# A change to a kernel

A Trainium2 kernel in raw Bass. Each change is traced through the code before it is run; then its result is given, and at the end why.

## The inputs

From the reference program:

~~~python
D_MODEL = 1024
BATCH = 1
SEQ = 512
DEPTH = 2
CHUNK = 64
RMS_EPS = 1e-6
S5_WIDTH = 512
S5_GROUP_CH = 16
S5_GROUPS = S5_WIDTH // S5_GROUP_CH
S5_STATE = 64
ML_HEADS = 4
ML_HEAD_DIM = 128
ML_WIDTH = ML_HEADS * ML_HEAD_DIM
ML_CONV = 4
AB_IN = S5_WIDTH + 3 * ML_WIDTH
AB_OUT = S5_WIDTH + ML_WIDTH
SWA_Q_HEADS = 16
SWA_KV_HEADS = 2
SWA_GROUP = SWA_Q_HEADS // SWA_KV_HEADS
SWA_HEAD_DIM = 64
SWA_WINDOW = 128
SWA_WIN_CHUNKS = SWA_WINDOW // CHUNK
SWA_QKV = (SWA_Q_HEADS + 2 * SWA_KV_HEADS) * SWA_HEAD_DIM
N_REL_BUCKETS = 32
REL_MAX_DIST = 128
D_FF = 2816
FFN_CONV = 3
N_EVEN = (DEPTH + 1) // 2
N_ODD = DEPTH // 2
kernel_name = 'hybrid_s5_mlstm_swa_convffn'
~~~

The reference program's inputs, by name, type and shape:

~~~text
x: float32 [1, 512, 1024]
rel_bias: float32 [32, 16]
norm_mix_g: float32 [2, 1024]
norm_ffn_g: float32 [2, 1024]
norm_final_g: float32 [1024]
ffn_w_up: float32 [2, 1024, 5632]
ffn_conv_w: float32 [2, 3, 2816]
ffn_conv_b: float32 [2, 2816]
ffn_w_down: float32 [2, 2816, 1024]
ab_w_in: float32 [1, 1024, 2048]
s5_log_dt: float32 [1, 32]
s5_a_re: float32 [1, 32, 64]
s5_a_im: float32 [1, 32, 64]
s5_b_re: float32 [1, 32, 64, 16]
s5_b_im: float32 [1, 32, 64, 16]
s5_c_re: float32 [1, 32, 16, 64]
s5_c_im: float32 [1, 32, 16, 64]
s5_d: float32 [1, 512]
s5_w_glu: float32 [1, 512, 512]
ml_conv_w: float32 [1, 4, 512]
ml_conv_b: float32 [1, 512]
ml_w_q: float32 [1, 4, 128, 128]
ml_w_k: float32 [1, 4, 128, 128]
ml_w_gates: float32 [1, 1536, 8]
ml_b_gates: float32 [1, 8]
ml_norm_g: float32 [1, 512]
ab_w_out: float32 [1, 1024, 1024]
swa_w_qkv: float32 [1, 1024, 1280]
swa_b_qkv: float32 [1, 1280]
swa_sinks: float32 [1, 16]
swa_w_o: float32 [1, 1024, 1024]
~~~

## The kernel

This version passes the check below. Parts that the changes do not touch are left out, as marked.

~~~python
from contextlib import ExitStack
import numpy as np
import concourse.bass as bass
from concourse import mybir
P = 128
SEQ = 512
DM = 1024
KB = DM // P
D_FF = 2816
FJ = D_FF // P
HEADS = 4
SB = SEQ // P
GROUPS, GCH, STATE = 32, 16, 64
# ... lines 14 to 30 left out
T_UP = [27, 113]
T_DN = [T_UP[0] + 2 * FJ, T_UP[1] + 2 * FJ]
T_QKV = T_DN[0] + 3 * KB
NQKV = 10
# ... lines 35 to 37 left out
O_IN, O_QK, O_O, O_GLU, O_OUT = 0, 12, 16, 20, 24
O_UP = [32, 102]
O_DN = [O_UP[0] + 2 * FJ, O_UP[1] + 2 * FJ]
O_QKV = O_DN[0] + KB
O_WO = O_QKV + NQKV
assert O_WO + KB == O_UP[1]
RAWS, RING = 2, 4
IN_BANK = (0, 1, 2, 3, 4, 5, 6, 0, 1, 2, 3, 0, 1, 2, 3, 0, 1, 2, 3, 0)
COLS = {}
def _col(name, n):
    COLS[name] = (sum(w for _, w in COLS.values()), n)
for _n, _w in (("g_mix0", KB), ("g_ffn0", KB), ("g_mix1", KB), ("g_ffn1", KB), ("g_fin", KB),
               ("fw0", 4 * FJ), ("fw1", 4 * FJ), ("mlw", 4 * HEADS), ("mlb", HEADS), ("mlg", HEADS),
               ("bqkv", NQKV), ("sink", QH // 2), ("bgate", 1), ("ddiag", GROUPS),
               ("ldt", PAIRS), ("are", PAIRS), ("aim", PAIRS), ("wg", 12 * 8), ("selg", 8)):
    _col(_n, _w)
NCOL = sum(w for _, w in COLS.values())
OUT_TILES = [T_YA, T_YA, T_YA + 1, T_YA + 1] + [T_OUT + k for k in range(4)]
OUT_SPLITS = [None, T_YA + RING, None, T_YA + 1 + RING] + [T_OUT + k + RING for k in range(4)]
WO_TILES = [T_WO + m for m in range(KB)]
WO_SPLITS = [T_WO + m + RING for m in range(KB)]
ITEMS = 2 * KB
# ... lines 60 to 67 stand in the diff
    def __init__(self, sem):
        self.sem, self.n, self.i, self.per = sem, 0, None, 0
    def up(self, ins):
        ins.then_inc(self.sem, 1)
# ... lines 72 to 74 left out
    def enter(self, i, per):
        self.i, self.per, self.base = i, per, self.n
    def leave(self, iters):
        assert self.n - self.base == self.per, (self.n - self.base, self.per)
        self.i, self.n = None, self.base + self.per * iters
def build(nc, wstream, xT, params, bc, consts, band, outT, u_scratch):
# ... lines 81 to 83 left out
    def sem(name):
        return ctx.enter_context(nc.semaphore(name))
    top = [nc.sbuf_base + (-nc.sbuf_base) % 64]
    def at(name, shape, offset, dt=f32):
        return nc.alloc_sbuf_tensor_at(name, shape, dt, offset=offset)
# ... lines 89 to 94 left out
    raw = sb("raw", [P, RAWS, 8 * P])
    whi = sb("whi", [P, RING, 8 * P], f32r)
    wlo = sb("wlo", [P, RING, 8 * P], f32r)
    xn_at = top[0]
    xhi = sb("xhi", [P, KB, SEQ], f32r)
    xlo = sb("xlo", [P, KB, SEQ], f32r)
# ... lines 101 to 103 left out
    mean_w = sb("mean_w", [P, P])
    rstd = sb("rstd", [P, SEQ])
    sq = sb("sq", [P, 2, SEQ])
    ssum_at = top[0]
    ssum = sb("ssum", [P, SEQ])
    warm = sb("warm", [P, 1])
    prm = sb("prm", [P, NCOL + 1])
    def col(name, j=0, parts=P):
        o = COLS[name][0] + j
        return prm[0:parts, o:o + 1]
    def cols(name, parts=P):
        o, n = COLS[name]
        return prm[0:parts, o:o + n]
    base = top[0]
# ... lines 118 to 127 left out
    ahi, alo, gpad, cbuf, sbuf, vbuf, abuf = plan(
# ... lines 129 to 146 left out
    xin = at("xin", [P, KB, SEQ], m1_at)
# ... lines 148 to 163 left out
    ebuf = at("ebuf", [P, SB, SEQ], xn_at + 8 * 2048)
    nmrow = at("nmrow", [HEADS, 2, SEQ], ssum_at - 4096)
    qk2, aj2 = plan(("qk2", [P, 2 * PAIRS, SUP], f32), ("aj2", [P, 2 * PAIRS, SUP], f32), start=ssum_at)
    tail = sigo_at + 8192 + size([P, 2, PAIRS, NCH + 1]) + 2048
    bcp, xpad, cacc, xcf, ptmp, sm, qq, acol = plan(
        ("bcp", [P, 4, PAIRS * GCH], f32), ("xpad", [P, 3 + SEQ], f32), ("cacc", [P, SEQ], f32),
        ("xcf", [P, SEQ], f32), ("ptmp", [P, 4, 256], f32), ("sm", [P, 40, PAIRS], f32),
        ("qq", [P, 2, SUP, PAIRS], f32), ("acol", [P, SB, HEADS], f32), start=tail)
    pt_at = tail + 4096 + 2112 + 2 * 2048
    rtmp = at("rtmp", [P, 2, 2, PAIRS, GCH], tail + 4096 + 2112)
    lf = at("lf", [HEADS, SEQ], tail + 4096)
    st1 = at("st1", [P, 2 * PAIRS, SUP], pt_at)
    st2 = at("st2", [P, 2 * PAIRS, SUP], pt_at + 1024)
    fre, fim = ff[:, 0, :, :], ff[:, 1, :, :]
    gre, gim = gg[:, 0, :, :], gg[:, 1, :, :]
    (aq, akd, avT, vwin, bandsb, sbuf2, pbuf, ptb, ohi, olo, st) = plan(
        ("aq", [P, 8, SEQ], f32), ("akd", [P, 2, WIN + SEQ], f32), ("avT", [P, WIN + SEQ], f32),
        ("vwin", [P, NC, P], f32), ("bandsb", [P, 8, P], f32), ("sbuf2", [P, 2, 4, KW], f32),
# ... lines 182 to 195 stand in the diff
    mean_done, rstd_done, rms_done = sem("mean_done"), sem("rstd_done"), sem("rms_done")
    xhi_done, xlo_done = sem("xhi_done"), sem("xlo_done")
    dve_step, act_step, pool_step = sem("dve_step"), sem("act_step"), sem("pool_step")
    conv_done, silu_done, a_done, ahi_done, alo_done = (sem(n) for n in (
        "conv_done", "silu_done", "a_done", "ahi_done", "alo_done"))
# ... lines 201 to 206 left out
    dt_done, g_built, lam_sq = sem("dt_done"), sem("g_built"), sem("lam_sq")
# ... lines 208 to 227 left out
    kt_copied, kt_ready = sem("kt_copied"), sem("kt_ready")
    kdup_in = sem("kdup_in")
    qkv_done, vwin_ready, vwin_copied = sem("qkv_done"), sem("vwin_ready"), sem("vwin_copied")
    asc_ready, asc_read, asc_done, aexp_done, anorm_done, apt_ready, apt_copied, ao_ready = (sem(n) for n in (
# ... lines 232 to 239 stand in the diff
            eng.wait_ge(tile_used, t[1] * t[2] + used_count(t[0]))
        elif t == T_QK:
            eng.wait_ge(qk_ready, 8)
        elif t in (T_GLU, T_GLU + 1):
            eng.wait_ge(glu_ready, 2 * (t - T_GLU + 1))
        else:
            eng.wait_ge(tile_used, used_count(t))
# ... lines 247 to 257 stand in the diff
            sp.dma_start(raw[:, s, :], wstream[t]).then_inc(raw_in[s], 16)
        def loads(t0, t1):
            with sp.Fori(t0 // 2, t1 // 2) as r:
                need0, need1 = sp.snap(r * 2 - 1), sp.snap(r * 2)
                sp.wait_ge(lo_done, need0)
# ... lines 263 to 269 stand in the diff
        sp.wait_ge(out_freed, 4)
        sp.dma_start(u_scratch.rearrange("m p s c -> p m (s c)"), uperm[:, :, :]).then_inc(u_saved, 16)
        load(9, 1, 8)
        sp.wait_ge(u_saved, 16)
        for s in range(CH):
            src = u_scratch.rearrange("m (g i) s c -> i (m g) s c", i=GCH)[:, :, CH - 1 - s, :]
            sp.dma_start(uc[s * GCH:(s + 1) * GCH, :, :], src).then_inc(u_back, 16)
        for t in range(10, 20):
            load(t, t % RAWS, t - 1)
        sp.wait_ge(k_final, 1)
        sp.wait_ge(toep_clear, 1)
        for t in range(CH):
            sp.dma_start(toep[(CH - 1 - t) * GCH:P, t, :, :],
# ... lines 283 to 285 left out
        sp.wait_ge(yb_done, HEADS)
        sp.wait_ge(galo_done, 4)
        sp.dma_start(h[:, :, :], xT).then_inc(x_back, 16)
        load(22, 0, 21)
        load(T_OUT, 1, T_OUT - 1)
        loads(T_OUT + 1, T_QKV + 5)
        sp.wait_ge(tile_used, used_count(T_DN[0] + 3 * KB - 1))
        sp.dma_start(bandsb[:, :, :], band).then_inc(band_in, 16)
        loads(T_QKV + 5, T_QKV + 7)
        sp.wait_ge(qkv_done, 1)
        sp.dma_start(akd[AHD:P, 0, WIN:], akd[0:AHD, 0, WIN:]).then_inc(kdup_in, 16)
# ... lines 297 to 309 stand in the diff
        G = nc.gpsimd
        def do(ins):
            steps.up(ins)
        def settle():
            pool.wait_ge(pool_step, steps.value())
        G.memset(ones[:, :], 1.0)
        G.memset(prm[:, NCOL:NCOL + 1], EPS)
        G.memset(mean_w[:, :], 1.0 / DM).then_inc(consts_set, 1)
        G.memset(xpad[:, 0:3], 0.0)
        G.memset(xs[:, :, :, 0:1], 0.0).then_inc(pads_set, 1)
# ... lines 320 to 322 left out
        def add_square(n, m):
            pool.wait_ge(sq_done, n + 1)
            if m == 0:
                pool.wait_ge(mean_done, n // KB)
                G.tensor_copy(ssum[:, :], sq[:, m % 2, :]).then_inc(acc_done, 1)
            else:
                pool.wait_ge(acc_done, n)
                G.tensor_tensor(ssum[:, :], ssum[:, :], sq[:, m % 2, :], ALU.add).then_inc(acc_done, 1)
        pool.wait_ge(params_in, 16)
# ... lines 332 to 362 left out
        G.tensor_tensor(den, Tt[:, 0, :], Tt[:, 1, :], ALU.add).then_inc(lam_sq, 1)
        pool.wait_ge(dt_done, 1)
# ... lines 365 to 404 left out
        def g_step(s, src, br, bi, last=None):
# ... lines 406 to 410 left out
            steps.up(ins) if last is None else ins.then_inc(last, 1)
# ... lines 412 to 434 left out
        G.tensor_scalar(neg, neg, -1.0, None, ALU.mult).then_inc(g_built, 1)
        pool.wait_ge(mean_done, 1)
# ... lines 437 to 447 left out
        G.tensor_scalar(i2[:, 0, :, :], i2[:, 1, :, :], -1.0, None, ALU.mult).then_inc(prep_done, 1)
# ... lines 449 to 478 left out
        G.memset(xs[:, 0, :, 0:1], 0.0).then_inc(scan_done, 1)
        sum_squares(1)
        sum_squares(2)
        for w in range(2 * NC):
            p4 = pbuf[:, w % 4, :, 0:KW - 1]
            pool.wait_ge(asum_inv, w + 1)
            G.tensor_tensor(p4, p4, st[:, w % 4, 2, :].unsqueeze(2).to_broadcast([P, 4, P]),
                            ALU.mult).then_inc(anorm_done, 1)
# ... lines 487 to 496 stand in the diff
        A = nc.scalar.activation
        def split_hi(t, i=0, per=0):
            act.wait_ge(raw_in[t % RAWS], i * (8 * per) + 16 * (t // RAWS + 1))
            if t >= RING:
                wait_tile_used(act, (t - RING, i, per) if per else t - RING)
            A(whi[:, t % RING, :], raw[:, t % RAWS, :], ACT.Copy).then_inc(hi_done, 1)
        def square(src, n, slot, i=0, per=0):
# ... lines 504 to 524 stand in the diff
        root_mean_square(0)
        for t in range(1, 12):
            if 4 <= t < 8:
                m = t - 4
                split_hi(t + RING)
# ... lines 530 to 534 left out
                A(xchi[:, m, :], xcf[:, :], ACT.Copy).then_inc(xchi_done, 1)
            else:
                split_hi(t + RING)
        for b in range(8):
            act.wait_ge(m1_ready, b + 1)
            dst = (m1re if b < 4 else m1im)[:, 4 * (b % 4):4 * (b % 4) + 4, :]
            A(dst, bank[4 + b % 4][:, :].rearrange("p (j q) -> p j q", q=P), ACT.Copy).then_inc(m1_copied, 1)
        act.wait_ge(s5in_ready, 2)
        for hd in range(HEADS):
            act.wait_ge(qk_ready, HEADS + hd + 1)
            A(kT[:, hd, :], bank[IN_BANK[O_QK + hd]][:, :], ACT.Copy).then_inc(k_evac, 1)
# ... lines 546 to 552 left out
        for hd in range(HEADS):
            act.wait_ge(vtok_ready, hd + 1)
            A(vtok[:, hd, :, :], bank[5 + hd % 3][:, :].rearrange("p (s v) -> p s v", v=P),
              ACT.Copy).then_inc(vtok_copied, 1)
# ... lines 557 to 560 left out
        A(lf[:, :], lf[:, :], ACT.Exp, scale=-1.0).then_inc(expf_done, 1)
        act.wait_ge(expf_done, 1)
        A(lf[:, :], lf[:, :], ACT.Ln, bias=1.0).then_inc(lnf_done, 1)
        split_hi(T_O + 1 + RING)
        act.wait_ge(k_ready, 1)
        A(kt[:, :], bank[7][:, :], ACT.Copy).then_inc(kt_copied, 1)
        act.wait_ge(sum_rows, 1)
        A(nmrow[:, 1, :], nmrow[:, 1, :], ACT.Exp, scale=-2.0).then_inc(emrow_done, 1)
        split_hi(T_O + 2 + RING)
        for m in range(4):
            if m == 3:
                split_hi(T_O + 3 + RING)
            act.wait_ge(out_freed, O_O + m + 1)
            A(sigo[:, m, :], sigo[:, m, :], ACT.Sigmoid).then_inc(sigo_done, 1)
        act.preload_act_table_set("natural_log_exp_and_others")
        def decay(hd, s):
# ... lines 577 to 579 left out
            A(ebuf[:, s, P * s:], bank[2][:, P * s:], ACT.Exp, bias=acol[:, s, hd:hd + 1]).then_inc(e_done, 1)
        def head_squares(hd):
# ... lines 582 to 584 left out
            A(hsq[:, :], bank[NUM_BANK[hd]][:, :], ACT.Square).then_inc(hsq_done, 1)
            if hd >= 2:
                act.wait_ge(yb_done, hd - 1)
            A(dsq[:, hd % 2, :], bank[NUM_BANK[hd] + 1][:, :], ACT.Square, scale=DEN_SCALE ** 0.5).then_inc(dsq_done, 1)
        def head_factor(hd):
# ... lines 590 to 592 left out
            A(dsq[:, hd % 2, :], dsq[:, hd % 2, :], ACT.Exp, scale=-0.5).then_inc(hfac_done, 1)
        def head_hi(hd):
            act.wait_ge(o_scaled, hd + 1)
            A(xhi[:, 4 + hd, :], hb[:, hd % 2, :], ACT.Copy).then_inc(ybhi_done, 1)
        def s5_output(q):
            act.wait_ge(y_ready, q + 1)
            A(ysb[:, q // 2, :, 4 * (q % 2):4 * (q % 2) + 4, :].rearrange("p t j i -> p j t i"),
              bank[q % 2][:, :].rearrange("p (j t i) -> p j t i", t=CH, i=GCH), ACT.Copy).then_inc(y_copied, 1)
        def s5_gelu(half):
# ... lines 602 to 607 left out
            for m in (2 * half, 2 * half + 1):
                A(xhi[:, m, :], ga[:, m, :], ACT.Copy).then_inc(gahi_done, 1)
# ... lines 610 to 633 left out
        def gated_hi(m):
            act.wait_ge(out_freed, O_GLU + m + 1)
            A(xhi[:, m, :], yaf[:, m, :], ACT.Copy).then_inc(yahi_done, 1)
# ... lines 637 to 645 left out
        def residual_squares(splits, o0, n, g):
            for m in range(KB):
                if m < KB - 1 and splits[m]:
                    split_hi(splits[m])
                if m == KB - 1 and n == 1:
                    for b in range(KB - 1):
                        act.wait_ge(x_free, b + 1)
                        A(xhi[:, b, :], h[:, b, :], ACT.Copy, scale=col(g, b)).then_inc(xhi_done, 1)
                act.wait_ge(out_freed, o0 + m + 1)
                if m == KB - 1 or n == 3:
                    A(xhi[:, m, :], h[:, m, :], ACT.Copy, scale=col(g, m)).then_inc(xhi_done, 1)
                square(h[:, m, :], KB * n + m, m % 2)
            split_hi(splits[-1])
        def mlp(l):
            t0, d0 = T_UP[l], T_DN[l]
            with act.Fori(0, FJ // 2) as i:
                for jj in range(2):
                    j = FJ * l + jj
                    split_hi(t0 + 2 * jj + RING, i, 4)
                    split_hi(t0 + 2 * jj + 1 + RING, i, 4)
                    act.wait_ge(conv_done, i * 2 + (j + 1))
                    A(sbuf[:, :], cbuf[:, :], ACT.Silu).then_inc(silu_done, 1)
                    act.wait_ge(a_done, i * 2 + (j + 1))
                    A(ahi[:, i * 2 + jj, :], abuf[:, :], ACT.Copy).then_inc(ahi_done, 1)
            n = 1 + 2 * l + 1
            def down(i, last):
# ... lines 672 to 682 stand in the diff
                            o = COLS["g_mix1"][0] + m
                            A(xhi[:, i * 4 + m, :], h[:, i * 4 + m, :], ACT.Copy,
                              scale=prm[:, bass.ds(i * 4 + o, 1)]).then_inc(xhi_done, 1)
            if l == 0:
                with act.Fori(0, 2) as i:
                    down(i, False)
            else:
                down(0, False)
                down(1, True)
        residual_squares(OUT_SPLITS, O_OUT, 1, "g_ffn0")
        root_mean_square(1)
        mlp(0)
        root_mean_square(2)
# ... lines 696 to 703 left out
        def item_probs(v):
# ... lines 705 to 707 left out
            A(ptb[:, v % 2, :], bank[6][:, :], ACT.Copy).then_inc(apt_copied, 1)
        def item_hi(v):
            act.wait_ge(ao_ready, v + 1)
            A(ohi[:, v // 2, 256 * (v % 2):256 * (v % 2) + 256], bank[7][:, 0:256], ACT.Copy).then_inc(ohi_done, 1)
        for m in range(3):
            split_hi(T_QKV + m + RING)
            if m == 1:
                for b in range(2):
                    act.wait_ge(vwin_ready, b + 1)
                    A(vwin[:, 4 * b:4 * b + 4, :], bank[4 + b][:, :].rearrange("p (c v) -> p c v", v=P),
                      ACT.Copy).then_inc(vwin_copied, 1)
        for s in range(ITEMS + 3):
# ... lines 720 to 723 left out
            if s < ITEMS:
                item_exp(s)
            if s % 2 and s < 14:
                split_hi(T_QKV + 3 + s // 2 + RING)
# ... lines 728 to 734 stand in the diff
        V = nc.vector
        def settle():
            dve.wait_ge(dve_step, steps.value())
        def split_lo(t, i=0, per=0):
            dve.wait_ge(hi_done, i * per + (t + 1))
            V.tensor_tensor(wlo[:, t % RING, :], raw[:, t % RAWS, :], whi[:, t % RING, :].bitcast(f32),
                            ALU.subtract).then_inc(lo_done, 1)
        def operand_lo(src, g, k, m):
            dve.wait_ge(xhi_done, KB * k + m + 1)
            V.scalar_tensor_tensor(out=xlo[:, m, :], in0=src[:, m, :], scalar=col(g, m),
                                   in1=xhi[:, m, :].bitcast(f32), op0=ALU.mult,
                                   op1=ALU.subtract).then_inc(xlo_done, 1)
        def row_factor(n):
# ... lines 748 to 762 stand in the diff
                dve.wait_ge(acc_done, m)
                V.tensor_tensor(ssum[:, :], ssum[:, :], sq[:, m % 2, :], ALU.add).then_inc(acc_done, 1)
            else:
                V.tensor_copy(ssum[:, :], sq[:, 0, :]).then_inc(acc_done, 1)
        wait_tile_used(dve, 0)
        split_lo(RING)
        dve.wait_ge(lam_sq, 1)
        V.reciprocal(sm[:, 9, :], sm[:, 9, :]).then_inc(s5_recip, 1)
        row_factor(0)
# ... lines 772 to 775 left out
        def g_step(s):
# ... lines 777 to 779 left out
            part = slice(s * GCH, (s + 1) * GCH)
            steps.up(V.tensor_tensor(gg[:, 0, :, part], gtmp[:, 0, 0], gtmp[:, 1, 1], ALU.subtract))
            V.tensor_tensor(gg[:, 1, :, part], gtmp[:, 0, 1], gtmp[:, 1, 0], ALU.add).then_inc(g_mid, 1)
# ... lines 783 to 785 left out
        def read_out(s):
# ... lines 787 to 789 left out
            part = slice(s * GCH, (s + 1) * GCH)
            steps.up(V.tensor_tensor(ff[:, 0, :, part], rtmp[:, 0, 0], rtmp[:, 1, 1], ALU.add))
            V.tensor_tensor(ff[:, 1, :, part], rtmp[:, 0, 1], rtmp[:, 1, 0], ALU.subtract).then_inc(f_done, 1)
            settle()
            dve.wait_ge(f_done, s + 1)
        for t in range(12):
# ... lines 796 to 802 left out
            if t < 4:
                V.tensor_tensor(uperm[:, m, :].rearrange("p (s c) -> p c s", s=CH),
                                src[:, :].rearrange("p (c s) -> p c s", s=CH),
                                rstd[:, :].rearrange("p (c s) -> p c s", s=CH), ALU.mult).then_inc(out_freed, 1)
            elif t < 8:
                V.tensor_tensor(xpad[:, 3:], src[:, :], rstd[:, :], ALU.mult).then_inc(out_freed, 1)
                dve.wait_ge(out_freed, t + 1)
# ... lines 810 to 822 left out
                V.tensor_tensor(xclo[:, m, :], xcf[:, :], xchi[:, m, :].bitcast(f32),
                                ALU.subtract).then_inc(xclo_done, 1)
            else:
                if m == 0:
                    dve.wait_ge(u_saved, 16)
                V.tensor_tensor(vT[:, m, :], src[:, :], rstd[:, :], ALU.mult).then_inc(out_freed, 1)
# ... lines 829 to 834 left out
        for hd in range(HEADS):
            dve.wait_ge(qk_ready, hd + 1)
            dve.wait_ge(s5in_ready, 2) if hd == 0 else None
            V.tensor_copy(qT[:, hd, :], bank[IN_BANK[O_QK + hd]][:, :]).then_inc(out_freed, 1)
# ... lines 839 to 848 left out
        def out_gate(m):
            wait_tile_used(dve, T_O + m)
            V.tensor_tensor(sigo[:, m, :], bank[IN_BANK[O_O + m]][:, :], rstd[:, :], ALU.mult).then_inc(out_freed, 1)
# ... lines 852 to 854 left out
        V.tensor_scalar(g8[:, :], bank[4][0:104, :], col("bgate", 0, 104), None, ALU.add).then_inc(gates_copied, 1)
# ... lines 856 to 858 left out
        steps.up(V.scalar_tensor_tensor(out=lf[:, :], in0=bank[5][0:HEADS, :], scalar=0.0, in1=lf[:, :],
                                        op0=ALU.min, op1=ALU.subtract))
# ... lines 861 to 869 left out
        V.tensor_tensor(nmrow[:, 1, :], lf[:, :], fcum[:, :], ALU.add).then_inc(sum_rows, 1)
# ... lines 871 to 879 left out
        V.tensor_tensor(ksb[0:GCH, :, :], ksb[0:GCH, :, :], skip, ALU.add).then_inc(k_final, 1)
# ... lines 881 to 906 left out
        def head_sum(hd):
            dve.wait_ge(hms_ready, hd + 1)
            dve.wait_ge(floor_done, hd + 1)
            V.tensor_tensor(dsq[:, hd % 2, :], dsq[:, hd % 2, :], bank[3][:, :], ALU.add).then_inc(hms_added, 1)
# ... lines 911 to 914 left out
        def head_lo(hd):
            dve.wait_ge(ybhi_done, hd + 1)
            V.tensor_tensor(xlo[:, 4 + hd, :], hb[:, hd % 2, :], xhi[:, 4 + hd, :].bitcast(f32),
                            ALU.subtract).then_inc(yb_done, 1)
# ... lines 919 to 941 left out
        for m in range(4):
            dve.wait_ge(gahi_done, m + 1)
            V.tensor_tensor(xlo[:, m, :], ga[:, m, :], xhi[:, m, :].bitcast(f32),
                            ALU.subtract).then_inc(galo_done, 1)
        def gated_lo(m):
            dve.wait_ge(yahi_done, m + 1)
            V.tensor_tensor(xlo[:, m, :], yaf[:, m, :], xhi[:, m, :].bitcast(f32),
                            ALU.subtract).then_inc(ya_done, 1)
        def gated(m):
            dve.wait_ge(glusig_done, m + 1)
            V.tensor_tensor(yaf[:, m, :].rearrange("p (c s) -> p c s", s=CH),
                            ga[:, m, :].rearrange("p (s c) -> p c s", s=CH),
                            gsig[:, m, :].rearrange("p (s c) -> p c s", s=CH), ALU.mult).then_inc(out_freed, 1)
# ... lines 955 to 966 left out
        def residual(tiles, splits, o0, g, n):
            for m in range(KB):
                if m == KB - 1 and n == 1:
                    dve.wait_ge(out_freed, o0 + KB - 1)
# ... lines 971 to 975 left out
                V.tensor_tensor(h[:, m, :], h[:, m, :], bank[(o0 + m) % 4][:, :], ALU.add).then_inc(out_freed, 1)
                if m and n == 3:
                    dve.wait_ge(out_freed, o0 + m)
                    operand_lo(h, g, n, m - 1)
            dve.wait_ge(out_freed, o0 + KB)
# ... lines 981 to 983 left out
        def mlp(l):
            t0, d0, fw = T_UP[l], T_DN[l], "fw%d" % l
            V.memset(gpad[:, 0:2], 0.0)
            with dve.Fori(0, FJ // 2) as i:
                steps.enter(i, 4)
                for jj in range(2):
# ... lines 990 to 995 left out
                    V.tensor_tensor(gpad[:, 2:], bank[(O_UP[l] + 2 * jj) % 4][:, :], rstd[:, :],
                                    ALU.mult).then_inc(out_freed, 1)
                    dve.wait_ge(out_freed, i * 4 + (O_UP[l] + 2 * jj + 1))
                    if j:
                        dve.wait_ge(silu_done, i * 2 + j)
                    steps.up(V.tensor_scalar(cbuf[:, :], gpad[:, 2:], tap(2), tap(3), ALU.mult, ALU.add))
                    settle()
                    steps.up(V.scalar_tensor_tensor(out=cbuf[:, :], in0=gpad[:, 1:1 + SEQ], scalar=tap(1),
                                                    in1=cbuf[:, :], op0=ALU.mult, op1=ALU.add))
                    settle()
                    V.scalar_tensor_tensor(out=cbuf[:, :], in0=gpad[:, 0:SEQ], scalar=tap(0),
                                           in1=cbuf[:, :], op0=ALU.mult, op1=ALU.add).then_inc(conv_done, 1)
                    wait_tile_used(dve, (t0 + 2 * jj + 1, i, 4))
                    split_lo(t0 + 2 * jj + 1 + RING, i, 4)
                    V.tensor_tensor(vbuf[:, :], bank[(O_UP[l] + 2 * jj + 1) % 4][:, :], rstd[:, :],
                                    ALU.mult).then_inc(out_freed, 1)
                    dve.wait_ge(out_freed, i * 4 + (O_UP[l] + 2 * jj + 2))
                    dve.wait_ge(silu_done, i * 2 + (j + 1))
                    V.tensor_tensor(abuf[:, :], vbuf[:, :], sbuf[:, :], ALU.mult).then_inc(a_done, 1)
                    dve.wait_ge(ahi_done, i * 2 + (j + 1))
                    V.tensor_tensor(alo[:, i * 2 + jj, :], abuf[:, :], ahi[:, i * 2 + jj, :].bitcast(f32),
# ... lines 1017 to 1027 stand in the diff
                        if l == 0:
                            o = COLS["g_mix1"][0] + m
                            dve.wait_ge(out_freed, i * 4 + (O_DN[0] + m + 1))
                            dve.wait_ge(xhi_done, i * 4 + (2 * KB + m + 1))
                            V.scalar_tensor_tensor(
                                out=xlo[:, i * 4 + m, :], in0=h[:, i * 4 + m, :],
                                scalar=prm[:, bass.ds(i * 4 + o, 1)], in1=xhi[:, i * 4 + m, :].bitcast(f32),
                                op0=ALU.mult, op1=ALU.subtract).then_inc(xlo_done, 1)
            if l == 0:
                with dve.Fori(0, 2) as i:
                    down(i, False)
# ... lines 1039 to 1045 stand in the diff
        row_factor(2)
        V.memset(akd[:, :, 0:WIN], 0.0)
        steps.up(V.memset(avT[:, 0:WIN], 0.0))
        def qkv_tile(m):
            wait_tile_used(dve, T_QKV + m)
            src = bank[(O_QKV + m) % 4]
            if m == 0:
                for f in range(2):
                    r = slice(AHD * f, AHD * f + AHD)
                    ins = V.tensor_tensor(akd[r, f, WIN:], src[r, :], rstd[r, :], ALU.mult)
                    if f == 0:
                        steps.up(ins)
                ins.then_inc(out_freed, 1)
                settle()
                dve.wait_ge(out_freed, O_QKV + 1)
                for f in range(2):
                    r = slice(AHD * f, AHD * f + AHD)
                    ins = V.tensor_scalar(akd[r, f, WIN:], akd[r, f, WIN:], col("bqkv")[r, :], None, ALU.add)
# ... lines 1064 to 1066 left out
            V.tensor_tensor(dst, src[:, :], rstd[:, :], ALU.mult).then_inc(out_freed, 1)
            dve.wait_ge(out_freed, O_QKV + m + 1)
            V.tensor_scalar(dst, dst, col("bqkv", m), None, ALU.add).then_inc(qkv_done, 1)
        def scores(w):
            pair, part = w // 2, w % 2
# ... lines 1072 to 1077 left out
            V.scalar_tensor_tensor(
                out=s4, in0=bank[4 + w % 2][:, :].rearrange("p (j k) -> p j k", k=P), scalar=float(AHD) ** -0.5,
                in1=bandsb[:, pair:pair + 1, :].to_broadcast([P, 4, P]), op0=ALU.mult,
                op1=ALU.add).then_inc(asc_read, 1)
# ... lines 1082 to 1091 left out
        def item_lo(v):
            part = slice(256 * (v % 2), 256 * (v % 2) + 256)
            dve.wait_ge(ohi_done, v + 1)
            V.tensor_tensor(olo[:, v // 2, part], bank[7][:, 0:256], ohi[:, v // 2, part].bitcast(f32),
                            ALU.subtract).then_inc(olo_done, 1)
        for m in range(3):
            qkv_tile(m)
            split_lo(T_QKV + m + RING)
        dve.wait_ge(band_in, 16)
        for s in range(ITEMS + 4):
# ... lines 1102 to 1105 left out
            if s == 14:
                split_lo(T_WO + 3)
            if s < ITEMS:
                scores(s)
            if s % 2 and s < 14:
                qkv_tile(3 + s // 2)
            if s and s % 2 == 0 and s < 14:
# ... lines 1113 to 1122 stand in the diff
        def block3(dst, slot, b, rhi, rlo, start, stop):
            wh, wl = whi[:, slot, b * P:(b + 1) * P], wlo[:, slot, b * P:(b + 1) * P]
            MM(dst, wh, rhi, start=start, stop=False)
            MM(dst, wh, rlo, start=False, stop=False)
            return MM(dst, wl, rhi, start=False, stop=stop)
        def product(t, o, i=0, per=0, fresh=None, frees=False):
            pe.wait_ge(lo_done, i * per + (t + 1))
            if o >= 4:
                pe.wait_ge(out_freed, i * per + (o - 3))
            for b in range(KB):
                if fresh is not None:
                    pe.wait_ge(fresh[0], fresh[1] + b + 1)
                ins = block3(bank[o % 4][:, :], t % RING, b, xhi[:, b, :], xlo[:, b, :], b == 0, b == KB - 1)
                if frees and b < KB - 1:
                    ins.then_inc(x_free, 1)
            ins.then_inc(tile_used, 1)
        def mean(n):
            pe.wait_ge(acc_done, KB * (n + 1))
            MM(bank[7][:, :], mean_w[:, :], ssum[:, :], start=True, stop=True).then_inc(mean_done, 1)
        def transpose(dst, src, k):
            return nc.tensor.transpose(dst, src, ident[0:k, 0:k])
        pe.wait_ge(consts_set, 1)
# ... lines 1145 to 1153 stand in the diff
            ins.then_inc(tile_used, 1)
            if t == 2:
                mean(0)
        def project(t, o):
            pe.wait_ge(lo_done, t + 1)
            need = max([k + 1 for k in range(o) if IN_BANK[k] == IN_BANK[o]] + [0])
            if need:
                pe.wait_ge(out_freed, need)
            for b in range(KB):
                ins = block3(bank[IN_BANK[o]][:, :], t % RING, b, xhi[:, b, :], xlo[:, b, :],
                             b == 0, b == KB - 1)
            ins.then_inc(tile_used, 1)
# ... lines 1166 to 1168 left out
        pe.wait_ge(out_freed, 7)
        pe.wait_ge(rms_done, 1)
# ... lines 1171 to 1187 left out
        pe.wait_ge(lo_done, T_QK + 1)
        pe.wait_ge(xclo_done, HEADS)
        for b in range(8):
            o = O_QK + b % 4
            if b < 4:
                pe.wait_ge(out_freed, max(k + 1 for k in range(o) if IN_BANK[k] == IN_BANK[o]))
            else:
                pe.wait_ge(out_freed, o + 1)
# ... lines 1196 to 1237 left out
        def broadcast_row(hd, row):
# ... lines 1239 to 1243 left out
            MM(bank[2 + row][:, :], pick, nmrow[:, row, :], start=True, stop=True).then_inc(
# ... lines 1245 to 1251 left out
        def mean_square(hd):
            pe.wait_ge(hsq_done, hd + 1)
            pe.wait_ge(floor_done, hd + 1)
            MM(bank[3][:, :], mean_w[:, :], hsq[:, :], start=True, stop=True).then_inc(hms_ready, 1)
# ... lines 1256 to 1278 left out
        pe.wait_ge(out_freed, O_GLU)
# ... lines 1280 to 1285 left out
        for hd in range(HEADS):
            for s in range(SB):
# ... lines 1288 to 1295 left out
                MM(bank[NUM_BANK[hd] + 1][:, P * s:], ones[:, :], w, start=s == 0, stop=s == SB - 1).then_inc(w_used, 1)
# ... lines 1297 to 1317 left out
        pe.wait_ge(lo_done, T_GLU + 2)
# ... lines 1319 to 1327 left out
        pe.wait_ge(lo_done, T_YB + 2)
        for b in range(4, KB):
            pe.wait_ge(yb_done, b - 3)
            for m in range(4):
                ins = block3(bank[m][:, :], (T_YB + m // 2) % RING, 4 * (m % 2) + b - 4, xhi[:, b, :],
                             xlo[:, b, :], b == 4, False)
                if b == KB - 1 and m % 2:
                    ins.then_inc(tile_used, 1)
        for m in range(4):
            t = T_YA + m // 2
            pe.wait_ge(lo_done, t + 1)
            for b in range(4):
                if m == 0:
                    pe.wait_ge(ya_done, b + 1)
                ins = block3(bank[m][:, :], t % RING, 4 * (m % 2) + b, xhi[:, b, :], xlo[:, b, :], False, b == 3)
            if m % 2:
                ins.then_inc(tile_used, 1)
        for m in range(4):
            product(T_OUT + m, O_OUT + 4 + m, frees=m == 3)
        def mlp(l):
            for s in range(4):
                product(T_UP[l] + s, O_UP[l] + s, fresh=(xlo_done, KB * (1 + 2 * l)) if s == 0 else None)
                if s == 0:
                    mean(1 + 2 * l)
# ... lines 1352 to 1370 stand in the diff
            if m == 0:
                mean(2)
        pe.wait_ge(qkv_done, 2)
        for b in range(2):
# ... lines 1375 to 1378 left out
        def item_scores(w):
            pair, part = w // 2, w % 2
# ... lines 1381 to 1400 left out
        def item_out(v):
            pair, part = v // 2, v % 2
# ... lines 1403 to 1405 left out
            else:
                pe.wait_ge(rms_done, 3)
# ... lines 1408 to 1414 left out
        def wo_block(m, b):
            t, o = T_WO + m, O_WO + m
            if b == 0:
                pe.wait_ge(lo_done, t + 1)
                pe.wait_ge(out_freed, o - 3)
            pe.wait_ge(olo_done, 2 * b + 2)
            return block3(bank[o % 4][:, :], t % RING, b, ohi[:, b, :], olo[:, b, :], b == 0, b == KB - 1)
        for s in range(ITEMS + 3):
            if s < 14:
                m = 3 + s // 2
                t, o = T_QKV + m, O_QKV + m
                if s % 2 == 0:
                    pe.wait_ge(lo_done, t + 1)
                    pe.wait_ge(out_freed, o - 3)
                for b in range(4 * (s % 2), 4 * (s % 2) + 4):
                    ins = block3(bank[o % 4][:, :], t % RING, b, xhi[:, b, :], xlo[:, b, :], b == 0, b == KB - 1)
                if s % 2:
                    ins.then_inc(tile_used, 1)
# ... lines 1433 to 1441 left out
        for b in range(6, KB):
            for m in range(4):
                ins = wo_block(m, b)
                if b == KB - 1:
                    ins.then_inc(tile_used, 1)
        for m in range(4, KB):
            for b in range(KB):
# ... lines 1449 to 1458 stand in the diff
    return w.reshape(k, P, P).transpose(1, 0, 2).reshape(P, k * P)
def _tiles(w):
    return [_tile(w[:, c:c + P]) for c in range(0, w.shape[1], P)]
def _columns(v):
# ... lines 1463 to 1469 left out
def kernel(**inputs):
# ... lines 1471 to 1487 left out
    def mlp(l):
# ... lines 1489 to 1492 left out
        for w in _tiles(a["ffn_w_down"][l]):
            for k0, k1 in ((0, 8), (8, 15), (15, FJ)):
                part = w[:, k0 * P:k1 * P]
# ... lines 1496 to 1506 left out
    wstream = np.ascontiguousarray(np.stack(stream))
# ... lines 1508 to 1510 left out
    prm = np.zeros((P, NCOL), f32)
# ... lines 1512 to 1541 left out
    xT = a["x"][0].T.reshape(KB, P, SEQ).transpose(1, 0, 2)
# ... lines 1543 to 1547 left out
    outT = nc.dram_tensor("outT", (P, KB, SEQ), dt, kind="ExternalOutput").ap()
# ... lines 1549 to 1553 left out
~~~

## The check

Each version is built for the chip and then run in the instruction-level simulator with its race detector on. The run must end, and the outputs must be finite and agree with the reference within bounds. A version can fail by a data race, a semaphore race, a deadlock, NaN or inf, wrong values, a read of memory that it has not written, or a refusal by the build. The simulator fills memory that was never written with NaN and refuses most reads of bytes that still belong to an earlier tile.

## Change 1, to the kernel above

~~~diff
--- before.py
+++ after.py
@@ -60,8 +60,6 @@
 WO_FIRST = {14: ((0, 0), (1, 0), (2, 0), (0, 1), (1, 1)), 15: ((2, 1), (3, 0), (3, 1), (0, 2), (1, 2)),
             16: ((2, 2), (3, 2), (0, 3), (1, 3), (2, 3)), 17: ((3, 3), (0, 4), (1, 4), (2, 4), (3, 4)),
             18: ((0, 5), (1, 5), (2, 5), (3, 5))}
-POOL_OUT = 2
-STORES = [2, 3, 0, 4, 5, 1, 6, 7]
 def used_count(t):
     return t + 1 if t < T_QK else t if t < T_GLU else t - 2
 class Steps:
@@ -182,14 +180,16 @@
         ("pbuf", [P, 4, 4, KW], f32), ("ptb", [P, 2, SEQ], f32), ("ohi", [P, 8, SEQ], f32r),
         ("olo", [P, 8, SEQ], f32r), ("st", [P, 4, 3, 4], f32))
     assert base + 5 * 16384 + 4096 <= h_at
-    outb = at("outb", [P, KB, SEQ], base)
+    outb = at("outb", [P, KB, SEQ], xn_at)
     bank = [ctx.enter_context(nc.psum_tensor(f"bank{b}", [P, SEQ], f32)) for b in range(8)]
     raw_in = [sem(f"raw_in{s}") for s in range(RAWS)]
+    half_in = [sem(f"half_in{t}") for t in range(RING)]
+    gain_in, half_hi, half_lo = sem("gain_in"), sem("half_hi"), sem("half_lo")
     hi_done, lo_done = sem("hi_done"), sem("lo_done")
     tile_used = sem("tile_used")
     out_freed = sem("out_freed")
     params_in, con_in, bc_in, band_in = sem("params_in"), sem("con_in"), sem("bc_in"), sem("band_in")
-    x_in = [sem(f"x_in{k}") for k in range(4)]
+    x_in = [sem(f"x_in{k}") for k in range(KB)]
     consts_set = sem("consts_set")
     pads_set = sem("pads_set")
     sq_done, acc_done = sem("sq_done"), sem("acc_done")
@@ -232,8 +232,11 @@
         "asc_ready", "asc_read", "asc_done", "aexp_done", "anorm_done", "apt_ready", "apt_copied", "ao_ready"))
     asum_inv = sem("asum_inv")
     out_done, out_saved = sem("out_done"), sem("out_saved")
+    half_ready, half_added, half_squared, half_mean, half_log, half_factor = (sem(n) for n in (
+        "half_ready", "half_added", "half_squared", "half_mean", "half_log", "half_factor"))
+    HALF = [slice(0, SEQ // 2), slice(SEQ // 2, SEQ)]
     x_free = sem("x_free")
-    hg_done, pool_out = sem("hg_done"), sem("pool_out")
+    last_bank = (bank[(O_DN[1] + KB - 1) % 4], bank[4])
     block = ctx.enter_context(nc.Block())
     def wait_tile_used(eng, t):
         if isinstance(t, tuple):
@@ -247,11 +250,24 @@
     @block.sync
     def _(sp):
         pairs_of = wstream[0:T_END - 1].rearrange("(r s) p f -> r s p f", s=RAWS)
-        sp.dma_start(prm[:, 0:NCOL], params).then_inc(params_in, 16)
-        for k in range(4):
-            sp.dma_start(xin[:, 2 * k:2 * k + 2, :], xT[:, 2 * k:2 * k + 2, :]).then_inc(x_in[k], 16)
-            if k in (0, 1):
-                sp.dma_start(raw[:, k, :], wstream[k]).then_inc(raw_in[k], 16)
+        sp.dma_start(prm[:, 0:KB], params[:, 0:KB]).then_inc(gain_in, 16)
+        for k in range(KB):
+            sp.dma_start(xin[:, k, :], xT[:, k, :]).then_inc(x_in[k], 16)
+            if k < 4:
+                part = slice(512 * (k % 2), 512 * (k % 2) + 512)
+                sp.dma_start(raw[:, k // 2, part], wstream[k // 2][:, part]).then_inc(
+                    raw_in[k // 2] if k % 2 else half_in[k // 2], 16)
+            if k == 0:
+                sp.dma_start(prm[:, KB:NCOL], params[:, KB:NCOL]).then_inc(params_in, 16)
+        for t in (2, 3):
+            for k in range(2):
+                part = slice(512 * k, 512 * k + 512)
+                if k:
+                    sp.wait_ge(lo_done, t - 1)
+                else:
+                    sp.wait_ge(half_lo, t - 1)
+                sp.dma_start(raw[:, t % RAWS, part], wstream[t][:, part]).then_inc(
+                    raw_in[t % RAWS] if k else half_in[t], 16)
         sp.dma_start(con[:, :, :], consts).then_inc(con_in, 16)
         def load(t, s, need):
             sp.wait_ge(lo_done, need)
@@ -263,7 +279,6 @@
                 sp.dma_start(raw[:, 0, :], pairs_of[r, 0]).then_inc(raw_in[0], 16)
                 sp.wait_ge(lo_done, need1)
                 sp.dma_start(raw[:, 1, :], pairs_of[r, 1]).then_inc(raw_in[1], 16)
-        loads(2, 4)
         sp.dma_start(bcp[:, :, :], bc).then_inc(bc_in, 16)
         for t in range(4, 9):
             load(t, t % RAWS, t - 1)
@@ -297,13 +312,11 @@
         sp.dma_start(akd[0:AHD, 1, WIN:], akd[AHD:P, 1, WIN:]).then_inc(kdup_in, 16)
         loads(T_QKV + 7, T_END - 1)
         load(T_END - 1, 0, T_END - 2)
-        for m in STORES:
-            if m < POOL_OUT:
-                sp.wait_ge(pool_out, m + 1)
-            else:
-                sp.wait_ge(out_done, m - POOL_OUT + 1)
-            sp.dma_start(outT[:, m, :], outb[:, m, :]).then_inc(out_saved, 16)
-        sp.wait_ge(out_saved, 16 * KB)
+        for k in range(8):
+            part, ms = HALF[k // 4], slice(2 * (k % 4), 2 * (k % 4) + 2)
+            sp.wait_ge(out_done, 2 * k + 2)
+            sp.dma_start(outT[:, ms, part], outb[:, ms, part]).then_inc(out_saved, 16)
+        sp.wait_ge(out_saved, 16 * 8)
     @block.gpsimd
     def _(pool):
         steps = Steps(pool_step)
@@ -487,10 +500,6 @@
         sum_squares(3)
         for m in range(KB - 1):
             add_square(KB * 4 + m, m)
-        pool.wait_ge(hg_done, POOL_OUT)
-        pool.wait_ge(rstd_done, 5)
-        for m in range(POOL_OUT):
-            G.tensor_tensor(outb[:, m, :], h[:, m, :], rstd[:, :], ALU.mult).then_inc(pool_out, 1)
     @block.scalar
     def _(act):
         steps = Steps(act_step)
@@ -504,21 +513,37 @@
             if n >= 2:
                 act.wait_ge(acc_done, i * per + n - 1)
             A(sq[:, slot, :], src, ACT.Square).then_inc(sq_done, 1)
+        def last_factor():
+            act.wait_ge(out_freed, O_DN[1])
+            for hf in range(2):
+                act.wait_ge(half_added, hf + 1)
+                if hf == 0:
+                    act.wait_ge(acc_done, 5 * KB - 2)
+                A(sq[:, (KB - 1) % 2, HALF[hf]], h[:, KB - 1, HALF[hf]], ACT.Square).then_inc(half_squared, 1)
+                if hf == 0:
+                    act.preload_act_table_set("natural_log_exp_and_others")
+                act.wait_ge(half_mean, hf + 1)
+                A(rstd[:, HALF[hf]], bank[7 - hf][:, HALF[hf]], ACT.Ln, bias=prm[:, NCOL:NCOL + 1]).then_inc(half_log, 1)
+                act.wait_ge(half_log, hf + 1)
+                A(rstd[:, HALF[hf]], rstd[:, HALF[hf]], ACT.Exp, scale=-0.5).then_inc(half_factor, 1)
         def root_mean_square(n):
             A(warm[:, :], prm[:, NCOL:NCOL + 1], ACT.Sqrt)
             act.wait_ge(mean_done, n + 1)
             if n:
-                act.wait_ge(out_freed, (0, O_GLU, O_DN[0], O_WO, O_DN[1])[n])
+                act.wait_ge(out_freed, (0, O_GLU, O_DN[0], O_WO)[n])
             A(rstd[:, :], bank[7][:, :], ACT.Sqrt, bias=prm[:, NCOL:NCOL + 1]).then_inc(rms_done, 1)
         act.wait_ge(consts_set, 1)
         A(warm[:, :], prm[:, NCOL:NCOL + 1], ACT.Exp)
-        act.wait_ge(params_in, 16)
-        A(sm[:, 39, :], cols("ldt"), ACT.Exp).then_inc(dt_done, 1)
-        for t in range(RING):
-            act.wait_ge(x_in[t], 16)
-            for m in (2 * t, 2 * t + 1):
-                A(xhi[:, m, :], xin[:, m, :], ACT.Copy, scale=col("g_mix0", m)).then_inc(xhi_done, 1)
-            split_hi(t)
+        act.wait_ge(gain_in, 16)
+        for k in range(KB):
+            act.wait_ge(x_in[k], 16)
+            A(xhi[:, k, :], xin[:, k, :], ACT.Copy, scale=col("g_mix0", k)).then_inc(xhi_done, 1)
+            t, part = k // 2, slice(512 * (k % 2), 512 * (k % 2) + 512)
+            act.wait_ge(raw_in[t % RAWS] if k % 2 else half_in[t], 16 * (t // RAWS + 1) if k % 2 else 16)
+            A(whi[:, t, part], raw[:, t % RAWS, part], ACT.Copy).then_inc(hi_done if k % 2 else half_hi, 1)
+            if k == 0:
+                act.wait_ge(params_in, 16)
+                A(sm[:, 39, :], cols("ldt"), ACT.Exp).then_inc(dt_done, 1)
         for m in range(KB):
             square(xin[:, m, :], m, m % 2)
         split_hi(RING)
@@ -672,11 +697,8 @@
                 for s in range(12):
                     if not (last and s >= 8):
                         split_hi(d0 + s + RING, i, 12)
-                    if s % 3 == 2:
+                    if s % 3 == 2 and not (last and s == 11):
                         m = s // 3
-                        if last and s == 11:
-                            for k in range(POOL_OUT):
-                                A(h[:, k, :], h[:, k, :], ACT.Copy, scale=col("g_fin", k)).then_inc(hg_done, 1)
                         act.wait_ge(out_freed, i * 4 + (O_DN[l] + m + 1))
                         square(h[:, i * 4 + s // 3, :], KB * n + s // 3, (s // 3) % 2, i, 4)
                         if l == 0:
@@ -728,7 +750,7 @@
         residual_squares(WO_SPLITS, O_WO, 3, "g_ffn1")
         root_mean_square(3)
         mlp(1)
-        root_mean_square(4)
+        last_factor()
     @block.vector
     def _(dve):
         steps = Steps(dve_step)
@@ -748,15 +770,18 @@
             dve.wait_ge(rms_done, n + 1)
             V.reciprocal(rstd[:, :], rstd[:, :]).then_inc(rstd_done, 1)
             dve.wait_ge(rstd_done, n + 1)
+        dve.wait_ge(gain_in, 16)
+        for k in range(KB):
+            dve.wait_ge(x_in[k], 16)
+            dve.wait_ge(xhi_done, k + 1)
+            V.scalar_tensor_tensor(out=xlo[:, k, :], in0=xin[:, k, :], scalar=col("g_mix0", k),
+                                   in1=xhi[:, k, :].bitcast(f32), op0=ALU.mult,
+                                   op1=ALU.subtract).then_inc(xlo_done, 1)
+            t, part = k // 2, slice(512 * (k % 2), 512 * (k % 2) + 512)
+            dve.wait_ge(hi_done if k % 2 else half_hi, t + 1)
+            V.tensor_tensor(wlo[:, t, part], raw[:, t % RAWS, part], whi[:, t, part].bitcast(f32),
+                            ALU.subtract).then_inc(lo_done if k % 2 else half_lo, 1)
         dve.wait_ge(params_in, 16)
-        for t in range(RING):
-            dve.wait_ge(x_in[t], 16)
-            for m in (2 * t, 2 * t + 1):
-                dve.wait_ge(xhi_done, m + 1)
-                V.scalar_tensor_tensor(out=xlo[:, m, :], in0=xin[:, m, :], scalar=col("g_mix0", m),
-                                       in1=xhi[:, m, :].bitcast(f32), op0=ALU.mult,
-                                       op1=ALU.subtract).then_inc(xlo_done, 1)
-            split_lo(t)
         for m in range(KB):
             dve.wait_ge(sq_done, m + 1)
             if m:
@@ -1017,11 +1042,11 @@
                                     ALU.subtract).then_inc(alo_done, 1)
             steps.leave(FJ // 2)
             def down(i, last):
-                for s in range(12):
+                for s in range(8 if last else 12):
                     wait_tile_used(dve, (d0 + s, i, 12))
                     if not (last and s >= 8):
                         split_lo(d0 + s + RING, i, 12)
-                    if s % 3 == 2:
+                    if s % 3 == 2 and not (last and s == 11):
                         m = s // 3
                         V.tensor_tensor(h[:, i * 4 + m, :], h[:, i * 4 + m, :], bank[(O_DN[l] + m) % 4][:, :],
                                         ALU.add).then_inc(out_freed, 1)
@@ -1039,7 +1064,10 @@
             else:
                 down(0, False)
                 down(1, True)
-            dve.wait_ge(out_freed, O_DN[l] + KB)
+                wait_tile_used(dve, T_DN[1] + 3 * 6 + 2)
+                V.tensor_tensor(h[:, KB - 2, :], h[:, KB - 2, :], bank[(O_DN[1] + 6) % 4][:, :],
+                                ALU.add).then_inc(out_freed, 1)
+            dve.wait_ge(out_freed, O_DN[l] + KB - l)
         dve.wait_ge(x_back, 16)
         residual(OUT_TILES, OUT_SPLITS, O_OUT, "g_ffn0", 1)
         mlp(0)
@@ -1113,10 +1141,22 @@
                 split_lo(T_QKV + 2 + s // 2 + RING)
         residual(WO_TILES, WO_SPLITS, O_WO, "g_ffn1", 3)
         mlp(1)
-        row_factor(4)
-        for m in range(POOL_OUT, KB):
-            V.scalar_tensor_tensor(out=outb[:, m, :], in0=h[:, m, :], scalar=col("g_fin", m), in1=rstd[:, :],
-                                   op0=ALU.mult, op1=ALU.mult).then_inc(out_done, 1)
+        def add_half(hf):
+            dve.wait_ge(half_ready, hf + 1)
+            V.tensor_tensor(h[:, KB - 1, HALF[hf]], h[:, KB - 1, HALF[hf]], last_bank[hf][:, HALF[hf]],
+                            ALU.add).then_inc(half_added, 1)
+        def scale_half(hf, ms):
+            dve.wait_ge(half_factor, hf + 1)
+            for m in ms:
+                V.scalar_tensor_tensor(out=outb[:, m, HALF[hf]], in0=h[:, m, HALF[hf]], scalar=col("g_fin", m),
+                                       in1=rstd[:, HALF[hf]], op0=ALU.mult, op1=ALU.mult).then_inc(out_done, 1)
+        add_half(0)
+        dve.wait_ge(half_added, 1)
+        scale_half(0, range(0, 4))
+        add_half(1)
+        scale_half(0, range(4, KB))
+        dve.wait_ge(half_added, 2)
+        scale_half(1, range(0, KB))
     @block.tensor
     def _(pe):
         MM = nc.tensor.matmul
@@ -1145,9 +1185,9 @@
         for _ in range(12):
             MM(bank[6][:, 0:P], ones[:, :], ones[:, :], start=True, stop=True)
         for t in range(RING):
-            pe.wait_ge(lo_done, t + 1)
             for b in (2 * t, 2 * t + 1):
                 pe.wait_ge(xlo_done, b + 1)
+                pe.wait_ge(lo_done if b % 2 else half_lo, t + 1)
                 for m in range(4):
                     ins = block3(bank[m][:, :], t, 4 * (b % 2) + m, xhi[:, b, :], xlo[:, b, :],
                                  b == 0, b == KB - 1)
@@ -1352,19 +1392,46 @@
             with pe.Fori(1, FJ // 2) as i:
                 for s in range(4):
                     product(T_UP[l] + s, O_UP[l] + s, i, 4)
-            with pe.Fori(0, 2) as i:
-                for m in range(4):
-                    pe.wait_ge(out_freed, i * 4 + (O_DN[l] + m - 3))
-                    for part in range(3):
-                        t = T_DN[l] + 3 * m + part
-                        pe.wait_ge(lo_done, i * 12 + (t + 1))
-                        ks = (range(0, 8), range(8, 15), range(15, FJ))[part]
-                        for k in ks:
-                            if k == 0 or k == FJ - 2:
-                                pe.wait_ge(alo_done, FJ * (l + 1) - (2 if k == 0 else 0))
-                            ins = block3(bank[(O_DN[l] + m) % 4][:, :], t % RING, k - ks[0], ahi[:, k, :],
-                                         alo[:, k, :], k == 0, k == FJ - 1)
-                        ins.then_inc(tile_used, 1)
+            parts = (range(0, 8), range(8, 15), range(15, FJ))
+            def down(i, m):
+                pe.wait_ge(out_freed, i * 4 + (O_DN[l] + m - 3))
+                for part, ks in enumerate(parts):
+                    t = T_DN[l] + 3 * m + part
+                    pe.wait_ge(lo_done, i * 12 + (t + 1))
+                    for k in ks:
+                        if k == 0 or k == FJ - 2:
+                            pe.wait_ge(alo_done, FJ * (l + 1) - (2 if k == 0 else 0))
+                        ins = block3(bank[(O_DN[l] + m) % 4][:, :], t % RING, k - ks[0], ahi[:, k, :],
+                                     alo[:, k, :], k == 0, k == FJ - 1)
+                    ins.then_inc(tile_used, 1)
+            if l == 0:
+                with pe.Fori(0, 2) as i:
+                    for m in range(4):
+                        down(i, m)
+                return
+            for m in range(KB - 1):
+                down(m // 4, m % 4)
+            pe.wait_ge(out_freed, O_DN[1] + KB - 4)
+            for hf in range(2):
+                for part, ks in enumerate(parts):
+                    t = T_DN[1] + 3 * (KB - 1) + part
+                    if hf == 0:
+                        pe.wait_ge(lo_done, t + 1)
+                    for k in ks:
+                        ins = block3(last_bank[hf][:, HALF[hf]], t % RING, k - ks[0], ahi[:, k, HALF[hf]],
+                                     alo[:, k, HALF[hf]], k == 0, k == FJ - 1)
+                    if hf == 1 and part == 0:
+                        last_mean(0)
+                ins.then_inc(half_ready, 1)
+            last_mean(1)
+        def last_mean(hf):
+            if hf == 0:
+                pe.wait_ge(acc_done, KB * 5 - 1)
+                pe.wait_ge(rms_done, 4)
+            MM(bank[7 - hf][:, HALF[hf]], mean_w[:, :], ssum[:, HALF[hf]], start=True, stop=False)
+            pe.wait_ge(half_squared, hf + 1)
+            MM(bank[7 - hf][:, HALF[hf]], mean_w[:, :], sq[:, (KB - 1) % 2, HALF[hf]], start=False,
+               stop=True).then_inc(half_mean, 1)
         mlp(0)
         for m in range(3):
             product(T_QKV + m, O_QKV + m, fresh=(xlo_done, 2 * KB) if m == 0 else None)
@@ -1449,10 +1516,6 @@
                 ins = wo_block(m, b)
             ins.then_inc(tile_used, 1)
         mlp(1)
-        pe.wait_ge(acc_done, KB * 5 - 1)
-        MM(bank[7][:, :], mean_w[:, :], ssum[:, :], start=True, stop=False)
-        pe.wait_ge(sq_done, KB * 5)
-        MM(bank[7][:, :], mean_w[:, :], sq[:, (KB - 1) % 2, :], start=False, stop=True).then_inc(mean_done, 1)
     ctx.close()
 def _tile(w):
     k = w.shape[0] // P
~~~

### Trace

1. Hunks in order.
   - POOL_OUT and STORES go.
   - `outb` moves from `base` to `xn_at`.
   - New semaphores: `half_in` (4), `gain_in`, `half_hi`, `half_lo`, four more `x_in` (eight in place of four), and six for the last half-tiles. `hg_done` and `pool_out` go.
   - SP: `prm` in two DMAs, `xin` in eight, tiles 0 to 3 in half tiles; `loads(2, 4)` goes; eight half-row stores.
   - Pool: its output products go.
   - ACT: `last_factor`, a split start loop, `down` without its last square.
   - DVE: a split start loop, `down(1, True)` cut to 8, tile 6 added separately, `add_half`, `scale_half`.
   - PE: half waits at start, unrolled down products, tile 7 in two column halves, `last_mean` in banks 7 and 6.

2. `outb`: do live bytes lie at `xn_at`? `xn_at = top[0]` stands directly before `xhi` is made. `xhi` is 8*512*4 = 16384 bytes, as is `outb`. The last readers of `xhi` are the UP products of `mlp(1)`. DVE waits for `tile_used` of down tiles through T_DN[1]+20 before the first `outb` write, and TensorE matmuls complete in program order by the Trainium skill's TensorE page. In `mlp(1)` ACT writes no `xhi` in `down` (`if l == 0`). `ahi`, which PE still reads for half 1, starts at `base`, after `xn_at`. No live byte is hit.

3. `prm`: `params[:, 0:KB]` covers g_mix0, the first column group. ACT and DVE wait `gain_in` 16 before using it. ACT waits `params_in` before `cols("ldt")`; DVE waits it after its start loop. The EPS column NCOL is Pool's and lies outside both DMAs. Every printed read is covered.

4. Start counts. For k=0, half 0 of tile 0 raises `half_in[0]`; k=1 raises `raw_in[0]` to 16; k=2 and 3 do the same for tile 1. For t=2, half 0 waits `half_lo` 1 and raises `half_in[2]`; half 1 waits `lo_done` 1 and takes `raw_in[0]` to 32. ACT at k=5 (t=2) waits 16*(2//2+1)=32; at k=4, `half_in[2]` 16. At t=3 the waits are 2 and 2. `split_hi(4)` waits 48, raised by `load(4, 0, 3)`. Could a partial count pass a wait? The Trainium skill's DMA page warns about two DMAs in flight on one semaphore. Here tile 2's second DMA is issued after `lo_done` 1, which follows ACT's wait for the first, so only one is in flight.

5. Overwrite of `raw`. Half 0 of slot 0 is read by ACT (`half_hi`), then by DVE, which waits `half_hi` t+1 and raises `half_lo`. SP waits `half_lo`, so both readers are finished. `load(4)` waits only `lo_done` 3 but overwrites both halves: is the `half_lo` 3 reader covered? It precedes the `lo_done` 3 instruction on VectorE, a strict FIFO queue, and a held chain runs through it: DVE's odd step for t=2 comes after the even one. The skill guards same-engine dataflow less than this, but the kernel's `consts_set` after `ones` uses the same in-order completion from Pool to PE. Low risk.

6. Could the start deadlock? SP issues all eight `xin` and tiles 0 and 1 without waits. ACT k=0 needs x 0, half 0, and `params_in`, all issued. DVE follows ACT; t=2 needs only t=0. PE waits `half_lo` t+1 for even b and reads blocks 0 to 3 (columns 0 to 511), `lo_done` t+1 for odd b and blocks 4 to 7. Columns match.

7. Down loop, l=1. O_DN[1] = 102+44 = 146. PE runs m=0..6: m=6 gives `down(1, 2)`, bank 148%4 = 0, and waits out_freed 4+146+2-3 = 149, which frees item 148 in bank 0. The slot is unchanged by i since 12%4 = 0. DVE `down(1, True)` with s to 7 adds h4 and h5 and splits up to d0+12+7+4 = d0+23, the last tile. It then waits tile T_DN[1]+20 and adds h6 from bank 152%4 = 0. out_freed reaches 153 = O_DN+7, matching `KB - l`. ACT's square for h6 waits 4+146+2+1 = 153. Counts agree.

8. Tile 7. `last_bank[0]` is bank 153%4 = 1; PE waits out_freed 150, which frees item 149. Half 1 goes to bank 4, whose last reader was the attention score read on DVE, long before DVE's out_freed raises that PE has waited. DVE reads bank 1 while PE writes banks 4 and 7: no bank shared. Groups in bank 4 and bank 7 interleave, yet each `start=True` clears only its own bank. `tile_used` is not raised for the last three tiles; DVE's range(8) and ACT's `not (last and s >= 8)` leave no waiter.

9. Mean. Pool adds squares 32 to 38, so acc_done ends at 8+24+7 = 39 = KB*5-1; PE waits that and `rms_done` 4, the last ACT read of bank 7. ACT's square 39 uses slot 1 and waits acc_done 38, the count after index 37 was consumed. Bank 6's last ACT reader is the `ptb` copy, consumed by PE through `apt_copied`. The half-0 mean MM and ACT's Ln read bank 7; the half-1 MM uses bank 6, so Ln of half 0 does not share a bank with it.

10. Cycle test at the end: half_ready 1 → DVE half_added 1 → ACT half_squared 1 → PE `last_mean(0)` → half_mean 1 → ACT half_factor 1 → DVE scale 0. PE continues to half_ready 2 → add_half(1) → half_added 2 → ACT → `last_mean(1)`. `last_mean(0)` sits after half_ready 1 was attached, so the chain closes without a loop.

11. rstd: ACT overwrites it after out_freed O_DN[1] = 146, the last UP product. Ln then Exp at -0.5 gives the inverse root, with EPS as bias, and `half_log` stands between. DVE reads each half after half_factor. `preload_act_table_set` names a set under which the kernel already runs Square, Ln and Exp. Values are preserved.

12. Stores: out_done runs 1 to 8 for half 0 and 9 to 16 for half 1. SP k=0 waits 2, k=3 waits 8, k=7 waits 16; pairs match. `out_saved` is awaited at 128 in full, eight stores.

13. Semaphores: about 15 net are added; the total cannot be formed from the printed lines. The riskiest new access is `load(4)` over half 0 of `raw`, closed by DVE order behind `lo_done`; next is the bank 4 reuse. No fault is found; the forecast is a pass.

Verdict before the run: it passes the check (chance of passing: 83 in 100).

### Result

The version passed the check. It also gave the right result on a Trainium2 chip.

## Why change 1 passed

A near version failed with a data race:

~~~text
PsumBankConflict: PSUM bank conflict (core 0): PE WRITE(bank7) and the earlier Activation READ(bank7) both use PSUM bank 7, partitions 0-31, and nothing orders them: the earlier instruction is Activation instruction #547 and engine PE is only synchronized with Activation instructions through #546.
Prior Instruction I-1872 : ACT Activation wait:S[half_mean]>=1 out=[dt.float32@rstd_57_set:[[512, 128], [1, 256]]] in=[dt.float32@bank7_set:[[512, 128], [1, 256]], dt.float32@prm_61_set+443:[[444, 128], [1, 1]], 1, 0] func=ActivationFunctionType.Ln  update:S[half_log]++1
[cut]
~~~

From that version to this one:

~~~diff
--- before.py
+++ after.py
@@ -524,5 +524,5 @@
                     act.preload_act_table_set("natural_log_exp_and_others")
                 act.wait_ge(half_mean, hf + 1)
-                A(rstd[:, HALF[hf]], bank[7][:, HALF[hf]], ACT.Ln, bias=prm[:, NCOL:NCOL + 1]).then_inc(half_log, 1)
+                A(rstd[:, HALF[hf]], bank[7 - hf][:, HALF[hf]], ACT.Ln, bias=prm[:, NCOL:NCOL + 1]).then_inc(half_log, 1)
                 act.wait_ge(half_log, hf + 1)
                 A(rstd[:, HALF[hf]], rstd[:, HALF[hf]], ACT.Exp, scale=-0.5).then_inc(half_factor, 1)
@@ -1429,7 +1429,7 @@
                 pe.wait_ge(acc_done, KB * 5 - 1)
                 pe.wait_ge(rms_done, 4)
-            MM(bank[7][:, HALF[hf]], mean_w[:, :], ssum[:, HALF[hf]], start=True, stop=False)
+            MM(bank[7 - hf][:, HALF[hf]], mean_w[:, :], ssum[:, HALF[hf]], start=True, stop=False)
             pe.wait_ge(half_squared, hf + 1)
-            MM(bank[7][:, HALF[hf]], mean_w[:, :], sq[:, (KB - 1) % 2, HALF[hf]], start=False,
+            MM(bank[7 - hf][:, HALF[hf]], mean_w[:, :], sq[:, (KB - 1) % 2, HALF[hf]], start=False,
                stop=True).then_inc(half_mean, 1)
         mlp(0)
~~~

The place most easily broken is the last norm, where the halves overlap. ACT runs `ACT.Ln` on half 0 once `half_mean` reaches 1, while PE goes on to `last_mean(1)`. There the waits on `acc_done` and `rms_done` stand under `if hf == 0`, so the first matmul of half 1 is issued with nothing on PE that follows that Ln. `half_squared` 2, which ACT raises after it, guards only the second matmul.

`bank[7 - hf]` keeps this right: half 1 goes to bank 6, half 0 stays in bank 7.

The near version used `bank[7]` for both halves. Its message names the Ln that waits `half_mean` 1 and reads 256 columns of bank7 (#547), against a PE write, with PE synchronized only through #546. The PE instruction is cut; it is likely that first matmul of `last_mean(1)`. The halves are disjoint columns, yet the race stands: message and PSUM skill page both judge by bank and 32-partition quadrant, not address. By that page the overlap on a chip would raise `PSUM_COLLISION`; no chip run of the near version is shown.

Bank 6's earlier ACT reader, `item_probs`, precedes `root_mean_square(3)`, whose `rms_done` 4 PE awaits.

The trace in hindsight. The forecast was right. Step 9 decided it: "the half-1 MM uses bank 6, so Ln of half 0 does not share a bank with it". One wording in step 9 is false and changes nothing: the half-0 mean matmul writes bank 7, and only the Ln reads it, since TensorE cannot read PSUM. Recounted: 8+24+7 = 39 for `acc_done`, 146+7 = 153 for `out_freed`, 8*16 = 128 for `out_saved`, 17 semaphores added less 2.

Some closings rest on left-out lines: step 2 places `ahi` at `base`, step 9 has PE wait `apt_copied` for bank 6 (the printed `rms_done` 4 closes this), and step 11 has Ln already run under the preloaded set. Step 13 ranked `load(4)` riskiest and did not name the bank split. The simulator pass reports no race on `load(4)` or bank 4; the chip run gave right values.

To carry over. When a reduction is split into column halves so that one engine reads a half while PE writes the next, check that the halves use different PSUM banks or that a wait stands before the first matmul of the second half; disjoint columns of one bank do not suffice.
